# A change to a kernel

A Trainium2 kernel in Tile. Each change is traced through the code before it is run; then its result is given, and at the end why.

## The inputs

From the reference program:

~~~python
D_MODEL = 1024
BATCH = 1
SEQ = 1024
DEPTH = 1
DEC_BATCH = 1
DEC_SEQ = 32
PAST_LEN = 256
CHUNK = 64
HEAD_DIM = 64
H_MLSTM = 4
H_FOX = 8
G_GMLP = 4
D_MLSTM = H_MLSTM * HEAD_DIM
D_FOX = H_FOX * HEAD_DIM
D_GMLP = G_GMLP * HEAD_DIM
D_MIX = D_MLSTM + D_FOX + D_GMLP
MLP_CHUNK = 128
Q_BLOCK = 128
D_FF = ((8 * D_MODEL + 3 * 256 - 1) // (3 * 256)) * 256
IN_SIZES = (D_MLSTM, D_MLSTM, D_MLSTM, D_MLSTM, H_MLSTM, H_MLSTM, D_FOX, D_FOX, D_FOX, H_FOX, D_GMLP, D_GMLP)
N_IN = 4 * D_MLSTM + 2 * H_MLSTM + 3 * D_FOX + H_FOX + 2 * D_GMLP
ALPHA = (2 * DEPTH) ** 0.25
BETA = (8 * DEPTH) ** -0.25
LN_EPS = 1e-5
HN_EPS = 1e-6
FOX_SCALE = HEAD_DIM ** -0.5
kernel_name = "hybrid_mlstm_fox_gmlp_stream_step"
_drawn_inputs = setup_inputs
def setup_inputs(seed: int = 0) -> dict:
    key = jax.random.key(seed)
    ks = jax.random.split(key, 40)
    cnt = [0]
    def nk():
        cnt[0] += 1
        return ks[cnt[0] - 1]
    def nrm(shape, s=1.0):
        return s * jax.random.normal(nk(), shape, jnp.float32)
    def uni(shape, lo, hi):
        return jax.random.uniform(nk(), shape, jnp.float32, lo, hi)
    return {
        'x_prompt': nrm((BATCH, SEQ, D_MODEL)),
        'x_sample': nrm((DEC_BATCH, DEC_SEQ, D_MODEL)),
        'cache_fox_k': nrm((DEPTH, DEC_BATCH, PAST_LEN, H_FOX, HEAD_DIM)),
        'cache_fox_v': nrm((DEPTH, DEC_BATCH, PAST_LEN, H_FOX, HEAD_DIM)),
        'cache_fox_logf': jax.nn.log_sigmoid(3.5 + nrm((DEPTH, DEC_BATCH, PAST_LEN, H_FOX))),
        'state_mlstm_C': nrm((DEPTH, DEC_BATCH, H_MLSTM, HEAD_DIM, HEAD_DIM), 0.5),
        'state_mlstm_n': nrm((DEPTH, DEC_BATCH, H_MLSTM, HEAD_DIM), 0.5),
        'state_mlstm_m': nrm((DEPTH, DEC_BATCH, H_MLSTM)),
        'c_prompt': nrm((BATCH, D_MODEL)),
        'c_sample': nrm((DEC_BATCH, D_MODEL)),
        'w_ada': nrm((DEPTH, D_MODEL, 6 * D_MODEL), 0.5 * D_MODEL ** -0.5),
        'b_ada': nrm((DEPTH, 6 * D_MODEL), 0.05),
        'w_in': nrm((DEPTH, D_MODEL, N_IN), D_MODEL ** -0.5),
        'b_mlstm_i': nrm((DEPTH, H_MLSTM), 0.1),
        'b_mlstm_f': uni((DEPTH, H_MLSTM), 3.0, 6.0),
        'mlstm_norm_g': 1.0 + nrm((DEPTH, D_MLSTM), 0.05),
        'b_fox_f': uni((DEPTH, H_FOX), 2.0, 5.0),
        'gmlp_ln_g': 1.0 + nrm((DEPTH, D_GMLP), 0.05),
        'gmlp_ln_b': nrm((DEPTH, D_GMLP), 0.05),
        'gmlp_ws': nrm((DEPTH, G_GMLP, MLP_CHUNK, MLP_CHUNK), MLP_CHUNK ** -0.5),
        'gmlp_bs': 1.0 + nrm((DEPTH, G_GMLP, MLP_CHUNK), 0.1),
        'w_o': nrm((DEPTH, D_MIX, D_MODEL), BETA * D_MIX ** -0.5),
        'ln1_g': 1.0 + nrm((DEPTH, D_MODEL), 0.05),
        'ln1_b': nrm((DEPTH, D_MODEL), 0.05),
        'w_gate': nrm((DEPTH, D_MODEL, D_FF), D_MODEL ** -0.5),
        'w_up': nrm((DEPTH, D_MODEL, D_FF), D_MODEL ** -0.5),
        'w_down': nrm((DEPTH, D_FF, D_MODEL), BETA * D_FF ** -0.5),
        'ln2_g': 1.0 + nrm((DEPTH, D_MODEL), 0.05),
        'ln2_b': nrm((DEPTH, D_MODEL), 0.05),
    }
def setup_inputs(seed=0):
    import zlib
    import numpy as np
    out = dict(_drawn_inputs(seed))
    spreads = {}
    factors = {'cache_fox_logf': 31.829, 'mlstm_norm_g': 8.0, 'gmlp_bs': 3.118}
    for name, (base, spread) in spreads.items():
        noise = np.random.default_rng([zlib.crc32(name.encode()), seed]).standard_normal(out[name].shape)
        drawn = base * np.exp(spread * noise) if base else spread * noise
        out[name] = __import__('jax').numpy.asarray(drawn.astype(out[name].dtype))
    for name, factor in factors.items():
        out[name] = (out[name] * factor).astype(out[name].dtype)
    return out
~~~

## The kernel

This version passes the check below. Parts that the changes do not touch are left out, as marked.

~~~python
from contextlib import ExitStack
# ... lines 2 to 8 stand in the diff
ALU = mybir.AluOpType
AX = mybir.AxisListType
PSUM = bass.MemoryType.PSUM
DRAM = bass.MemoryType.DRAM
P = 128
# ... lines 14 to 16 left out
T = 1056
NS = 32
# ... lines 19 to 31 left out
HPA = 200
HPU = 3000
MLB = (1, 3, 5, 6, 7)
RESE = "pp"
ORDER = "q0 f0 q1 a f1 a q2 f2 k0 k1p s a q3 f3 a v q4 f4 a q5 f5 o a m0 q6 f6 a m1 q7 m2 f7 a m3"
# ... lines 37 to 48 stand in the diff
ALPHA = 2.0 ** 0.25
LN_EPS = 1e-5
HN_EPS = 1e-6
NEG = -1e30
def weave(*parts):
    parts = list(parts)
    while parts:
        for p in list(parts):
            if next(p, parts) is parts:
                parts.remove(p)
def f(ap):
    return ap.bitcast(F32)
class Kernel:
    def __init__(self, ctx, tc, d):
        self.ctx, self.tc, self.nc, self.d = ctx, tc, tc.nc, d
        self.n = 0
        self.adabufs = 2
        self.phase = "start"
    def pool(self, name, bufs=1, ctx=None, **kw):
        if "space" not in kw:
            kw["reuse_waits"] = "tile"
        return (ctx or self.ctx).enter_context(self.tc.tile_pool(name=name, bufs=bufs, **kw))
    def t(self, pool, shape, dt=F32, tag=None, bufs=None):
        self.n += 1
        kw = {} if bufs is None else {"bufs": bufs}
        return pool.tile(shape, dt, tag=tag, name=f"{self.phase}_{tag}_{self.n}", **kw)
    def load(self, out, in_):
        self.lastload = self.nc.sync.dma_start(out, in_)
        return self.lastload
    def store(self, out, in_):
        self.nc.sync.dma_start(out, in_)
    def weights(self, src, nk, ncol, eng=None, loaded=None):
# ... lines 81 to 83 left out
        for k0 in range(0, nk, step):
            w = step * ncol
            if loaded:
                raw = loaded[k0 // step]
            else:
                raw = self.t(self.wp, [P, 1056], F32, "raw", RAW)
                self.lastraw = self.load(raw[:, :w], src[:, k0 * ncol:k0 * ncol + w])
            hi = self.t(self.wp, [P, 1056], F32R, "whi", WB)
            lo = self.t(self.wp, [P, 1056], F32R, "wlo", WB)
            nc.scalar.copy(hi[:, :w], raw[:, :w])
            (eng or nc.vector).tensor_tensor(lo[:, :w], raw[:, :w], f(hi[:, :w]), ALU.subtract)
# ... lines 95 to 97 left out
    def gemm(self, ps, w, cols, xh, xl, start=True, stop=True, more=False):
        nc = self.nc
        n = len(w)
        for k in range(n):
            hi, lo = w[k][0][:, cols], w[k][1][:, cols]
# ... lines 103 to 105 left out
    def constants(self):
        nc, d = self.nc, self.d
        c = self.cst = self.pool("cst")
        t = lambda shape, tag, dt=F32: self.t(c, shape, dt, tag)
        self.colp = t([P, 92], "colp")
        self.ct = t([P, KT, 2], "ct")
        self.load(self.ct, d["cT"])
        self.ones32 = t([P, 32], "ones32")
# ... lines 114 to 131 stand in the diff
        nc.vector.memset(self.onesm, 1.0 / D)
# ... lines 133 to 141 stand in the diff
        e = t([P, KT, 2], "ce")
        nc.scalar.activation(e, self.ct, AF.Exp, scale=-1.0)
        nc.vector.tensor_scalar(e, e, 1.0, None, ALU.add)
# ... lines 145 to 167 stand in the diff
        pt = ps[:, 256:512]
        for half in range(2):
            nc.tensor.transpose(pt[:, half * P:(half + 1) * P], a[:, half * P:(half + 1) * P], self.ident)
        m = self.t(self.pada, [P, 4], F32, "adam", 2)
        nc.vector.tensor_reduce(m.rearrange("p (h j) -> p h j", h=2), pt.rearrange(
            "p (h g j) -> p h j g", h=2, g=4)[:, :, 0:2, :], AX.X, ALU.add)
        self.ada_end(u, m)
# ... lines 175 to 193 left out
    def h1(self, k, x):
# ... lines 195 to 199 left out
        for g in range(2):
# ... lines 201 to 203 left out
            nc.vector.tensor_tensor(lo[:, k, :], src, f(hi[:, k, :]), ALU.subtract)
        nc.scalar.copy(self.hs[:, k, 0:NS], h[:, S:])
        nc.vector.tensor_tensor(self.hs[:, k, NS:], h[:, S:], f(self.h1t[1][0][:, k, 512:]), ALU.subtract)
# ... lines 207 to 212 left out
    def fm_unit(self, src, evac, groups=(0, 1), eng=None):
        self.phase = "fm"
        w = self.weights(src, KT, P, eng)
        for o, n in self.ranges(groups):
            ps = self.t(self.pg, [P, 512], F32, "g")
            self.gemm(ps[:, :n], w, slice(0, P), *self.h1parts(o, n))
            evac(o, n, ps[:, :n])
    def fm_first(self, src):
        self.phase = "fm"
        parts = [(m, o, n) for o, n in ((0, 512), (512, 272), (784, 272)) for m in range(2)]
        banks = [self.t(p, [P, 512], F32, x) for p, x in
                 ((self.pg, "g"), (self.pg, "g"), (self.pg, "g"), (self.pss, "s"), (self.pss, "s"), (self.po, "o"))]
        a, x, raw = {}, {}, []
        def load(k):
            a[k] = self.ada_load(k, self.p0, "araw", AB)
            x[k] = self.h1_load(k)
        def load_w():
            i = len(raw)
            raw.append(self.t(self.wp, [P, 1056], F32, "raw", RAW))
            self.load(raw[i][:, :1024], src[:, 1024 * i:1024 * i + 1024])
# ... lines 233 to 235 left out
        self.ada(0, self.p0, "araw", AB, self.pt, "t", a[0])
        w = []
        for k in range(KT):
            if k < KT - 1:
# ... lines 240 to 242 left out
                self.ada(k + 1, self.p0, "araw", AB, self.pt, "t", a[k + 1])
            self.h1(k, x[k])
            self.phase = "fm"
            if k % 4 == 0:
                i = k // 4
                w += self.weights(src[:, 1024 * i:1024 * i + 1024], 4, 256, None, [raw[i]])
# ... lines 249 to 253 left out
        for (m, o, n), ps in zip(parts, banks):
# ... lines 255 to 258 left out
        for m in range(2):
            self.store(self.dmqk[:, m], out[m])
    def tm_unit(self, src, ncol, evac, tiles=range(9), eng=None):
        nc = self.nc
        self.phase = "tm"
        w = self.weights(src, KT, ncol, eng)
        for tt in tiles:
            ps = self.t(self.pg, [P, 512], F32, "g")
            for k in range(KT):
# ... lines 268 to 273 left out
                else:
                    if k:
                        nc.tensor.matmul(ps[:32, :ncol], self.hs[:, k, 0:NS], lo, start=False, stop=False)
                    nc.tensor.matmul(ps[:64, :ncol], self.hs[:, k, :], hi, start=k == 0, stop=k == 7)
                    if k == 0:
                        nc.tensor.matmul(ps[:32, :ncol], self.hs[:, k, 0:NS], lo, start=False, stop=False)
            if tt < 8:
                evac(tt, ps, P)
            else:
                tmp = self.t(self.sm, [NS, 264], F32, "tmsum", 1)
# ... lines 284 to 286 left out
                evac(tt, r, NS) if evac != self.evac_gmlp else evac(tt, r, NS, ps)
    def evac_v(self, half):
        nc = self.nc
        def evac(tt, ps, n):
# ... lines 291 to 298 stand in the diff
            self.store(self.d["o_v"][tt * P:(tt + 1) * P, cols], raw)
            hl = self.t(self.sm, [P, 4, 2, 64], F32R, "vhl", 2)
            src = ps[:, :256].rearrange("p (h e) -> p h e", h=4)
            nc.vector.tensor_copy(hl[:, :, 0, :], src)
            nc.vector.tensor_tensor(hl[:, :, 1, :], src, f(hl[:, :, 0, :]), ALU.subtract)
            self.store(self.dv[:, tt, 512 * half:512 * half + 512],
                       f(hl).rearrange("p h two e -> p (h two e)"))
        return evac
    def evac_raw(self, dst):
        nc = self.nc
        def evac(tt, ps, n):
            if tt < 8:
                raw = self.t(self.sm, [P, 256], F32, "traw", 2)
                nc.scalar.copy(raw, ps[:, :256])
                self.store(dst[:, tt, :], raw)
            else:
                self.store(dst[:n, tt, :], ps[:n, :256])
        return evac
    def rstd(self, out, var, eps, sp, tag, bufs=1):
# ... lines 318 to 320 left out
        v = self.t(sp, list(out.shape), F32, tag, bufs)
# ... lines 322 to 324 left out
    def evac_gv(self, tt, ps, n):
# ... lines 326 to 331 left out
        self.rstd(r[:n], mv[:n, 1:2], self.eps5[:n], self.sm, "brt")
        v = self.t(self.sm, [P, 256], F32, "traw", 2)
        nc.vector.tensor_scalar(v[:n], ps[:n, :256], mv[:n, 0:1], r[:n], ALU.subtract, ALU.mult)
        nc.gpsimd.tensor_tensor(v[:n], v[:n], self.rowg[:n, 0:256], ALU.mult)
        nc.gpsimd.tensor_tensor(v[:n], v[:n], self.rowg[:n, 256:512], ALU.add)
        self.store(self.dvn[:n, tt, :], v[:n])
        if tt == 8:
            self.store(self.d["o_vn"], v[:n])
    def evac_qk(self, h):
        nc = self.nc
        def evac(o, n, ps):
            hi = self.t(self.sm, [P, 272], F32R, "qkh", 3)
            lo = self.t(self.sm, [P, 272], F32R, "qkl", 2)
            kr = self.t(self.sm, [P, 272], F32, "qkr", 3)
            nc.scalar.activation(hi[:, :n], ps, AF.Copy, scale=self.qsc)
            nc.vector.scalar_tensor_tensor(lo[:, :n], ps, self.qsc, f(hi[:, :n]), ALU.mult, ALU.subtract)
            nc.gpsimd.tensor_tensor(kr[:, :n], f(hi[:, :n]), f(lo[:, :n]), ALU.add)
            self.store(self.dqh[h, :, o:o + n], f(hi[:, :n]))
# ... lines 350 to 356 stand in the diff
        def evac(o, n, ps):
            r = self.t(self.sm, [P, 272], F32, "qkr", 3)
            nc.scalar.activation(r[:, :n], ps, AF.Copy, scale=scale)
            self.store(self.dmqk[:, i, o:o + n], r[:, :n])
        return evac
    def gates(self):
        self.phase = "gates"
        nc, d = self.nc, self.d
        ctx = ExitStack()
        gp = self.pool("gates", ctx=ctx)
# ... lines 367 to 385 left out
        self.store(d["o_lf"].rearrange("(j p) h -> p j h", p=P), ls[:, 0:8, 4:12])
        self.store(d["o_lfs"], ls[:NS, 8, 4:12])
# ... lines 388 to 396 left out
        for j0 in (0, 4, 8):
            nj = min(4, 9 - j0)
            ps = self.t(self.pt, [P, 512], F32, "t")
            for j in range(nj):
                o = ps[:96, j * P:(j + 1) * P]
                nc.tensor.matmul(o, gs[:, j0 + j, :], self.tri, start=True, stop=False)
                nc.tensor.matmul(o, gl[:, j0 + j, :], self.ident, start=False, stop=True)
# ... lines 404 to 408 left out
        for j in range(8):
# ... lines 410 to 413 left out
            nc.vector.tensor_tensor(fr[64:72, 5, :], ft[64:72], f(fr[64:72, 4, :]), ALU.subtract)
            nc.vector.tensor_scalar(fr[64:72, 0:2, :], f(fr[64:72, 4:6, :]), -1.0, None, ALU.mult)
            nc.gpsimd.memset(f(fr[64:72, 2:4, :]), 1.0)
            self.store(self.dfs[:, :, j * P:(j + 1) * P], f(fr[64:72]))
        nc.vector.tensor_copy(self.sf[64:72, :], rb[64:72, 8, 0:NS])
# ... lines 419 to 443 left out
        nc.vector.tensor_copy(me[:, 8:9], M[:, 8, NS - 1:NS])
        self.store(d["o_m"], m0[:, 8:9])
        mes = t([4, 1], "mes")
        nc.vector.tensor_tensor(mes, me[:, 8:9], b[:, 8, NS - 1:NS], ALU.add)
        self.store(d["o_ms"], mes)
# ... lines 449 to 452 left out
        nc.vector.tensor_tensor(d0, m0x, me, ALU.subtract)
        self.store(self.dd0, d0)
        self.store(self.dM, M)
# ... lines 456 to 458 left out
        nc.vector.tensor_tensor(rs[32:36, 1:], m0x[:, 1:].unsqueeze(2).to_broadcast([4, 8, P]), M[:, 1:], ALU.subtract)
        nc.vector.scalar_tensor_tensor(rs[64:68], M, -1.0, b, ALU.mult, ALU.subtract)
        nc.vector.tensor_tensor(rs[96:100], rb[0:4], me.unsqueeze(2).to_broadcast([4, 9, P]), ALU.subtract)
        for j0 in (0, 4, 8):
            nj = min(4, 9 - j0)
            ps = self.t(self.pt, [P, 512], F32, "t")
            for j in range(nj):
                nc.tensor.transpose(ps[:, j * P:(j + 1) * P], rs[:, j0 + j, :], self.ident)
# ... lines 467 to 469 left out
        ctx.close()
# ... lines 471 to 485 left out
    def mlstm(self, j):
        self.phase = "mlstm"
# ... lines 488 to 512 left out
        self.phase = "mlstm"
        lean = self.nextm > 4
        w = mb if lean else t([P, 4, P], "mw")
        for h in range(4):
            nc.vector.scalar_tensor_tensor(w[:L, h, :L], mb[:L, h, :L], col[:L, 0, h:h + 1],
                                           self.maskbig[:L, :L], ALU.subtract, ALU.max)
# ... lines 519 to 525 left out
        self.phase = "mlstm"
        kt = self.t(self.pt, [P, 512], F32, "t")
        for i in range(2):
            nc.tensor.transpose(kt[:L, i * P:(i + 1) * P], qk[:, 2 + i, :L], self.ident)
        kw = t([P, 4, 64], "mkw")
        nc.vector.tensor_tensor(kw[:L], kt[:L, :256].rearrange("p (h e) -> p h e", h=4),
                                col[:L, 3, :].unsqueeze(2).to_broadcast([L, 4, 64]), ALU.mult)
        yield
        self.phase = "mlstm"
# ... lines 535 to 539 left out
        if j:
# ... lines 541 to 543 left out
            nc.vector.tensor_tensor(tot[:L], qi[:L, :260].rearrange("p (h e) -> p h e", h=4),
                                    col[:L, 1, :].unsqueeze(2).to_broadcast([L, 4, 65]), ALU.mult)
# ... lines 546 to 549 left out
        self.phase = "mlstm"
# ... lines 551 to 562 left out
        if j >= 7:
            oc, on = ("o_C", "o_n") if j == 7 else ("o_Cs", "o_ns")
            for a in range(2):
                r = slice(64 * a, 64 * a + 64)
                self.store(self.d[oc][r], C[r, :, 65 * a:65 * a + 64])
                self.store(self.d[on][r].unsqueeze(2), C[r, :, 65 * a + 64:65 * a + 65])
        yield
        self.phase = "mlstm"
# ... lines 571 to 574 left out
        bc = lambda x: x[:L].unsqueeze(2).to_broadcast([L, 4, 64])
# ... lines 576 to 581 left out
        nc.vector.tensor_tensor(hm[:L], hm[:L], bc(mu), ALU.subtract)
# ... lines 583 to 588 left out
        self.rstd(rs[:L], var[:L], self.eps6[:L], mx, "mrt")
# ... lines 590 to 592 left out
        self.phase = "mlstm"
        self.to_mix(hm.rearrange("p h e -> p (h e)"), j, L, 0, mx)
    def to_mix(self, x, j, L, k0, pool, bank=None):
        nc = self.nc
        ps = bank or self.t(self.pt, [P, 512], F32, "t")
        for i in range(2):
            nc.tensor.transpose(ps[:, i * P:i * P + L], x[:L, i * P:(i + 1) * P], self.ident[:L, :L])
# ... lines 600 to 603 left out
        self.store(self.dmix[c][:, k0:k0 + 2, o:o + L], s[:, :, :L])
    def evac_gmlp(self, tt, ps, n, bank=None):
# ... lines 606 to 620 left out
    def fox(self, h, chunks):
        self.phase = "fox"
# ... lines 623 to 626 left out
        b = self.foxbufs
        k1 = t([P, nk], F32R, "k1", b[0])
        qp = t([P, nq], F32R, "qp", b[1])
        k2 = t([68, nk], F32R, "k2", b[2])
# ... lines 631 to 639 left out
        self.load(f(k2[0:64]), self.dql[h, 64:128, :nk])
        self.load(f(k2[64:68]), self.dfs[h, 0:4, :nk])
        self.load(f(v), self.dv[:, :nb, h * P:(h + 1) * P])
        for tiles in chunks:
            o = tiles[0] * P - q0
            n = len(tiles) * P
            yield from self.fox_chunk(h, tiles, nk, n, k1, k2, qp[:, o:o + n], q2[:, o:o + n], v)
    def mixer_pool(self, name, ctx, bufs, **kw):
        self.mx = self.pool(name, ctx=ctx, **kw)
# ... lines 649 to 655 stand in the diff
        t = lambda shape, dt, tag, bufs: self.t(mx, shape, dt, tag, bufs)
        probs = []
        for i in tiles:
            n = (i + 1) * P
# ... lines 660 to 663 left out
            sums = self.t(mx, [P, 2], F32, "fsm", 3)
            pr = t([P, W], F32, "p", b[4])
            banks = []
            for x, (lo, hi) in enumerate(cuts):
# ... lines 668 to 670 left out
                nc.tensor.matmul(s[:, :w], q2[:, qc], k2[:, lo:hi], start=False, stop=True)
                if hi == n:
                    nc.vector.tensor_tensor_reduce(s[:, :w], s[:, :w], self.maskw[:, 512 - w:], -1.0,
                                                   mxs[:, 0:1] if x else -NEG, ALU.add, ALU.min, mxs[:, x:x + 1])
# ... lines 675 to 678 left out
            for x, (lo, hi) in enumerate(cuts):
                nc.scalar.activation(pr[:, lo:hi], banks[x][:, :hi - lo], AF.Exp, bias=m,
                                     scale=-1.0 if hi == n else 1.0, accum_out=sums[:, x:x + 1])
            if len(cuts) > 1:
                nc.vector.tensor_tensor(sums[:, 0:1], sums[:, 0:1], sums[:, 1:2], ALU.add)
            nc.vector.reciprocal(sums[:, 0:1], sums[:, 0:1])
            if FP[tiles[0] // 4]:
                nc.scalar.activation(pr[:, :n], pr[:, :n], AF.Copy, scale=sums[:, 0:1])
            else:
                nc.vector.tensor_scalar(pr[:, :n], pr[:, :n], sums[:, 0:1], None, ALU.mult)
            probs.append(pr)
            yield
            self.phase = "fox"
# ... lines 692 to 694 left out
        order = [0] + list(range(full, nb)) + list(range(1, full))
        step = 512 // nq
        held = None
        for x in range(0, nb, step):
            ps = self.t(self.pt, [P, 512], F32, "t")
            ph = t([P, 512], F32R, "pth", nph)
            pl = t([P, 512], F32R, "ptl", 2)
            at, blocks = 0, []
            for b in order[x:x + step]:
                first = max(0, b - tiles[0])
                for y in range(first, len(tiles)):
                    nc.tensor.transpose(ps[:, at + (y - first) * P:at + (y - first + 1) * P],
                                        probs[y][:, b * P:(b + 1) * P], self.ident)
                blocks.append((b, first * P, slice(at, at + nq - first * P)))
                at += nq - first * P
            nc.scalar.copy(ph[:, :at], ps[:, :at])
            nc.vector.tensor_tensor(pl[:, :at], ps[:, :at], f(ph[:, :at]), ALU.subtract)
            for b, lo, r in blocks:
# ... lines 713 to 719 left out
            self.phase = "fox"
        if held is not None:
            nc.tensor.matmul(o[:, :nq], v[:, 0, :], held[:, :nq], start=False, stop=True)
        tmp = t([64, nq], F32, "fo", 1)
# ... lines 724 to 727 left out
        o = tiles[0] * P - GO[c]
        self.store(self.dmix[c][64 * (h % 2):64 * (h % 2) + 64, 2 + h // 2, o:o + nq], r[:, :nq])
    def fox_sample(self):
        self.phase = "foxs"
# ... lines 732 to 738 stand in the diff
        nc.vector.tensor_copy(lp[:, :, 64:72], lf)
        ps = self.t(self.pt, [P, 512], F32, "t")
        for j in range(2):
            nc.tensor.matmul(ps[:96, j * P:(j + 1) * P], lp[:, j, :], self.tri, start=True, stop=True)
        fr = t([72, 2, N], "p", self.foxbufs[4])
# ... lines 744 to 746 left out
        nc.vector.tensor_scalar(F[:, PAST:], self.sf[64:72, :], F[:, PAST - 1:PAST], None, ALU.add)
        nc.vector.tensor_scalar(fr[64:72, 1, :], F, -1.0, None, ALU.mult)
        self.store(self.dsf, fr[64:72])
        q = t([66, 8, NS], "q2", self.foxbufs[1])
# ... lines 751 to 758 stand in the diff
        self.load(vc, d["cache_v"])
        for g in range(2):
            hs = slice(4 * g, 4 * g + 4)
            kc = t([66, 4, PAST], "k1", self.foxbufs[0])
# ... lines 763 to 766 left out
            for x in range(4):
                r = slice(32 * x, 32 * x + 32)
                nc.tensor.matmul(s[r, :PAST], q[:, 4 * g + x, :], kc[:, x, :], start=True, stop=True)
                nc.tensor.matmul(s[r, PAST:N], q[:, 4 * g + x, :], kn[:, 4 * g + x, :], start=True, stop=True)
            nc.vector.tensor_tensor(s[:, PAST:N], s[:, PAST:N], self.smask, ALU.add)
# ... lines 772 to 774 left out
            pr = t([P, N], "p", self.foxbufs[4])
# ... lines 776 to 778 left out
            ps = self.t(self.pt, [P, 512], F32, "t")
            for b in range(3):
                w = P if b < 2 else NS
                nc.tensor.transpose(ps[:w, b * P:(b + 1) * P], pr[:, b * P:b * P + w], self.ident)
            pT = t([P, 3, P], "pth", self.foxbufs[5])
            nc.scalar.copy(pT[:, 0:2, :].rearrange("p b q -> p (b q)"), ps[:, 0:256])
            nc.scalar.copy(pT[0:NS, 2, :], ps[0:NS, 256:384])
            o = self.t(self.po, [P, 512], F32, "o")
            for x in range(4):
                h = 4 * g + x
                r = slice(64 * (x % 2), 64 * (x % 2) + 64)
# ... lines 790 to 796 stand in the diff
            self.store(self.dmix[1][:, 2 + 2 * g:4 + 2 * g, 512:544], res)
    def ln_begin(self, eng, pivot=True, early=False):
        st = {"eng": eng, "pivot": pivot, "sum": False, "order": range(KT)}
        if early:
# ... lines 801 to 808 left out
    def ln_pivot(self, st, z, sl, pool=None, tag="t"):
        nc = self.nc
        ps = self.t(pool or self.pt, [P, 512], F32, tag)
# ... lines 812 to 814 left out
        nc.vector.tensor_tensor(z[:, 0, sl], z[:, 0, sl], st["pv"][:, sl], ALU.subtract)
# ... lines 816 to 829 left out
    def ln_stats(self, st, sl):
        nc = self.nc
        n = sl.stop - sl.start
        pm = self.t(self.pt, [P, 512], F32, "t")[:, :n]
        more = st.get("more", [])
        for i, x in enumerate([st["zs"][:, sl]] + [x for x, _ in more]):
            nc.tensor.matmul(pm, self.onesm, x, start=i == 0, stop=i == len(more))
        pq = self.t(self.pt, [P, 512], F32, "t")[:, :n]
        for i, x in enumerate([st["qs"][:, sl]] + [x for _, x in more]):
            nc.tensor.matmul(pq, self.onesm, x, start=i == 0, stop=i == len(more))
# ... lines 840 to 842 left out
        nc.vector.scalar_tensor_tensor(v, pq, self.epsa, v, ALU.add, ALU.subtract)
# ... lines 844 to 858 left out
    def wo_mix(self, c, ks, cuts=None):
        self.phase = f"wo{c}"
        nc = self.nc
        for a, b in cuts or MM[c]:
            for k in ks:
# ... lines 864 to 866 left out
                nc.vector.tensor_tensor(self.hl[c][a][:, k], r, f(self.hh[c][a][:, k]), ALU.subtract)
# ... lines 868 to 871 left out
    def wo(self, c, st, cuts, eng, res=None):
        self.phase = f"wo{c}"
# ... lines 874 to 878 left out
        for m in range(KT):
# ... lines 880 to 883 left out
            ps = [self.t(self.pg, [P, 512], F32, "g") for _ in cuts]
# ... lines 885 to 893 left out
    def sublayer_end(self, c, z, m, ps, gate, st, a, b):
        sl = slice(a, b)
        pivot = st and st["pivot"]
        if pivot and m:
            self.nc.gpsimd.tensor_tensor(z[:, m, sl], z[:, m, sl], st["pv"][:, sl], ALU.subtract)
# ... lines 899 to 906 left out
    def ln1(self, c, st, a, b):
        self.phase = f"lna{c}"
        nc, z, hh, hl, sl = self.nc, self.z[c], self.hh[c][a], self.hl[c][a], slice(a, b)
        r, e = self.ln_stats(st, sl)
        for k in range(KT):
            yield
            self.phase = f"lna{c}"
            zk = z[:, k, sl]
            nc.vector.tensor_tensor(zk, zk, e, ALU.subtract)
# ... lines 916 to 920 left out
            if c:
                self.store(self.dh[:, k, sl], h)
            nc.scalar.copy(hh[:, k], h)
            nc.vector.tensor_tensor(hl[:, k], h, f(hh[:, k]), ALU.subtract)
    def ln1_res(self, c):
        self.phase = f"lna{c}"
# ... lines 927 to 945 left out
    def up(self, c, j, act, pool, cuts, w=None):
        self.phase = f"up{c}"
# ... lines 948 to 950 left out
        for a, b in cuts:
            ps = []
            for i in range(2):
                p = self.t((self.pg, self.pu)[i], [P, 512], F32, self.utag[i])[:, :b - a]
# ... lines 955 to 957 left out
                if i == 0:
                    yield
                    self.phase = f"up{c}"
# ... lines 961 to 966 left out
            nc.vector.tensor_tensor(s, ps[0], s, ALU.mult)
            nc.vector.tensor_tensor(s, ps[1], s, ALU.mult)
            nc.scalar.copy(ah[:, a:b], s)
            self.lastal = nc.vector.tensor_tensor(al[:, a:b], s, f(ah[:, a:b]), ALU.subtract)
# ... lines 971 to 984 stand in the diff
        whole = [self.t(self.ph, [P, 4352], F32R, x, 1) for x in ("ah", "al")]
        self.T = [[x[:, i:i + 2176].rearrange("p (k n) -> p k n", k=4) for x in whole] for i in (0, 2176)]
        a, b = slice(0, 272), slice(272, 544)
        def rows(k):
            x, y = ((self.t(self.px, [P, 544], F32, "c", 2) for _ in range(2)) if k % 2 else
                    (f(self.t(self.px, [P, 544], F32R, z, 1)) for z in ("w2h", "w2l")))
# ... lines 991 to 995 left out
        for k in range(4):
            self.phase = "sup"
            x, y = ahead[k]
            with self.tc.issue_after(self.lastal.ins):
                tt(y[:, b], y[:, b], x[:, b], ALU.subtract)
                tt(x[:, b], x[:, a], x[:, b], ALU.subtract)
                stt(x[:, a], x[:, a], -1.0, y[:, b], ALU.mult, ALU.subtract)
                stt(y[:, a], x[:, a], -1.0, y[:, a], ALU.mult, ALU.subtract)
            for z, (h, l) in zip((x, y), self.T):
                nc.scalar.copy(h[:, k], z)
                tt(l[:, k], z, f(h[:, k]), ALU.subtract)
# ... lines 1007 to 1009 left out
    def corner_store(self):
        for i, x in enumerate(self.whole):
            self.store(self.dx[:, i], f(x[:, 0:4, 256:512]))
    def corner_load(self):
        for i, x in enumerate(self.whole):
            self.load(f(x[:, 0:4, 256:512]), self.dx[:, i])
    def sup_operand0(self):
        nc = self.nc
        tt, stt = nc.vector.tensor_tensor, nc.vector.scalar_tensor_tensor
        self.T0 = ([self.t(self.pT, [P, 4, 512], F32R, x, 1) for x in ("th", "tl")],
                   [self.t(self.pT, [P, 4, 256], F32R, x, 1) for x in ("uh", "ul")])
        a, b = slice(0, 256), slice(256, 512)
        ys = [f(self.t(self.px, [P, 512], F32R, "w2h", 1)), f(self.t(self.px, [P, 512], F32R, "w2l", 1)),
              self.t(self.px, [P, 512], F32, "c", 1), self.t(self.px, [P, 512], F32, "raw2", 1)]
        (th, tl), (uh, ul) = self.T0
        for k in range(4):
            self.phase = "sup"
            x, y = self.t(self.p2, [P, 544], F32, "sil", SIL)[:, :512], ys[k]
            for q, o in ((k, x), (k + 4, y)):
                nc.scalar.activation(o, self.z[0][:, q], AF.Identity, bias=self.modcol("sh2", q)[0],
                                     scale=self.modcol("sc2", q)[0])
            tt(y[:, b], y[:, b], x[:, b], ALU.subtract)
            tt(x[:, b], x[:, a], x[:, b], ALU.subtract)
            stt(x[:, a], x[:, a], -1.0, y[:, b], ALU.mult, ALU.subtract)
            stt(y[:, a], x[:, a], -1.0, y[:, a], ALU.mult, ALU.subtract)
            nc.scalar.copy(th[:, k], x)
            tt(tl[:, k], x, f(th[:, k]), ALU.subtract)
            nc.scalar.copy(uh[:, k], y[:, b])
            tt(ul[:, k], y[:, b], f(uh[:, k]), ALU.subtract)
            yield
        yield
        self.phase = "sup"
        h, l = self.whole
        for k in range(4):
            nc.scalar.copy(h[:, k, b], ys[k][:, a])
            tt(l[:, k, b], ys[k][:, a], f(h[:, k, b]), ALU.subtract)
        yield
    def sup(self, c, j, act, pool):
        self.phase = f"sup{c}"
# ... lines 1049 to 1053 left out
        raw = [self.t(self.wp, [P, 1056], F32, "raw", RAW)[:, :1024] for _ in range(2)]
        raw.append(self.t(self.px, [P, 512], F32, "raw2", 1))
        self.load(raw[0], self.d["w_gu"][j][:, :1024])
        self.load(raw[1], self.dp[j].rearrange("p b n -> p (b n)"))
        self.lastraw = self.load(raw[2], self.d["w_gu"][j][:, 1536:])
        lo, hi = slice(0, 512), slice(512, 1024)
        def split(h, l, x):
            nc.scalar.copy(h, x)
            tt(l, x, f(h), ALU.subtract)
            return [(h[:, k * P:k * P + P], l[:, k * P:k * P + P]) for k in range(x.shape[1] // P)]
        big = lambda x: split(*(self.t(self.wp, [P, 1056], F32R, y, WB)[:, :1024] for y in ("whi", "wlo")), x)
        w1 = big(raw[0])
        add = (nc.vector if c else nc.gpsimd).tensor_tensor
        add(raw[0][:, lo], raw[0][:, lo], raw[1][:, hi], ALU.add)
        add(raw[0][:, hi], raw[0][:, hi], raw[0][:, lo], ALU.add)
        w3 = big(raw[0])
        w4 = big(raw[1])
        w2 = split(*(self.t(self.px, [P, 512], F32R, x, 1) for x in ("w2h", "w2l")), raw[2])
# ... lines 1072 to 1079 left out
        def bank():
            self.nbank += 1
            i = self.nbank % 2
            return self.t((self.pg, self.pu)[i], [P, 512], F32, self.utag[i])[:, :n]
        prod = lambda ps, w, x, start=True: self.gemm(ps, w, slice(0, P), *x, start, True, not start)
        small = lambda: self.t(self.p2, [P, 272], F32, "tmp", 4)[:, :n]
        part = lambda: self.t(self.px, [P, 272], F32, "u", 2) if c else small()
        ct = self.t(self.px, [P, 2 * n], F32, "c", 1 + c)
# ... lines 1088 to 1099 left out
        self.phase = f"sup{c}"
# ... lines 1101 to 1118 left out
        self.lastal = tt(al, ct, f(ah), ALU.subtract)
        yield
        self.phase = f"sup{c}"
    def last_weights(self, dst, units):
# ... lines 1123 to 1126 left out
        for i, (hi, lo) in zip(units, dst):
            raw = self.t(self.wp, [P, 1056], F32, "raw", RAW)
            self.load(raw[:, :w], self.d["w_dn"][i][:, j0 * 256:(j0 + nj) * 256])
            nc.scalar.copy(hi, raw[:, :w])
            (nc.gpsimd if LWE else nc.vector).tensor_tensor(lo, raw[:, :w], f(hi), ALU.subtract)
            out[i] = [(hi[:, k * 256:(k + 1) * 256], lo[:, k * 256:(k + 1) * 256]) for k in range(nj)]
        return out
    def pivot(self, c):
        st = self.ln_begin(self.nc.gpsimd, early=True)
        st["pivot"] = False
        self.phase = f"dn{c}"
        for a, b in MM[c]:
            self.ln_pivot(st, self.z[c], slice(a, b), self.pg, "g")
            for m in range(1, KT):
                z = self.z[c][:, m, a:b]
                st["eng"].tensor_tensor(z, z, st["pv"][:, a:b], ALU.subtract)
        return st
    def down(self, c, g, act, cuts, st=None, kept=None):
        j0, nj = GROUPS[g]
        for m in st["order"] if st else range(KT):
            self.phase = f"dn{c}"
# ... lines 1148 to 1151 left out
            for a, b in cuts:
                p = self.t((self.pg, self.pu)[m % 2], [P, 512], F32, self.utag[m % 2])
# ... lines 1154 to 1156 left out
    def ln2_end(self, c, st, a, b):
        self.phase = f"lnb{c}"
        nc, z = self.nc, self.z[c]
        r, e = self.ln_stats(st, slice(a, b))
        for k0, k1 in ((0, 4), (4, 6), (6, 7), (7, 8)):
            zk = z[:, k0:k1, a:b]
            for x, op in ((e, ALU.subtract), (r, ALU.mult)):
                nc.vector.tensor_tensor(zk, zk, x.unsqueeze(1).to_broadcast([P, k1 - k0, b - a]), op)
            for k in range(k0, k1):
# ... lines 1166 to 1168 left out
                if k % 2 or k >= 6:
                    self.store(self.d["o_yT"][q:k + 1, :, GO[c] + a:GO[c] + b].rearrange("k p n -> p k n"),
                               z[:, q:k + 1, a:b])
    def ln2(self, c, st, a, b):
        self.phase = f"lnb{c}"
        nc, z = self.nc, self.z[c]
        r, e = self.ln_stats(st, slice(a, b))
        for k in range(KT):
            yield
            self.phase = f"lnb{c}"
            zk = z[:, k, a:b]
            g, o = self.colp[:, 64 + k:65 + k], self.colp[:, 72 + k:73 + k]
            nc.vector.tensor_tensor(zk, zk, e, ALU.subtract)
# ... lines 1182 to 1184 left out
            if k % 2 or k0 == k and k >= 6 and c:
                self.store(self.d["o_yT"][k0:k + 1, :, GO[c] + a:GO[c] + b].rearrange("k p n -> p k n"),
                           z[:, k0:k + 1, a:b])
    def mixers(self):
        self.fox_sample()
        for h in range(8):
# ... lines 1191 to 1194 left out
            weave(*parts)
    def run(self):
# ... lines 1197 to 1205 left out
        self.dvn = t([P, 9, 256], "dvn")
        self.dfs = t([8, 6, S], "dfs")
        self.dsf = t([8, 2, PAST + NS], "dsf")
        self.dM = t([4, 9, P], "dM")
# ... lines 1210 to 1220 stand in the diff
        s3 = ExitStack()
        self.pss = self.pool("pss", NB[2], ctx=s3, space=PSUM)
        self.po = self.pool("po", 1, ctx=s3, space=PSUM)
        self.wp = self.pool("wp")
        self.constants()
        s1, s6 = ExitStack(), ExitStack()
        self.p1 = self.pool("p1", ctx=s1, side="right")
        self.sm = self.pool("sm", 2, ctx=s1, side="right")
        p1a = self.pool("p1a", ctx=s6, side="right")
        self.h1t = [[self.t(p, [P, KT, n], F32R, x) for x in ("h1h", "h1l")] for p, n in zip((p1a, self.p1), GN)]
        self.hs = self.t(self.p1, [P, KT, 2 * NS], F32R, "hs")
# ... lines 1232 to 1239 left out
        self.p0 = self.pada = self.pool("p0", ctx=s0)
        self.c32 = self.t(self.cst, [P, KT, 32], F32, "c32")
        nc.vector.memset(self.c32, 0.0)
        nc.vector.tensor_copy(self.c32[:, :, 0:2], self.cs)
        self.fm_first(w2[0])
        s0.close()
        after = ExitStack()
# ... lines 1247 to 1250 left out
        for g in range(4):
            nc.gpsimd.tensor_tensor(self.wsp[:, g, :], self.wsp[:, g, :], self.tri, ALU.mult)
        sl = ExitStack()
        self.pl = self.pada = self.pool("pl", ctx=sl)
        w1 = d["w_in_v"]
        rest = list(range(16, 20)) + list(range(8, 16))
        def more(n):
            for u in rest[:n]:
                self.ada(u, self.pl, "late", 1, self.pt, "t")
# ... lines 1260 to 1288 left out
        for x in ORDER.split():
            if x[0] in "fm" and HPA:
                with tc.high_priority(HPA):
                    weave(*[iter(emit(y)) for y in x.split("+")])
            else:
                weave(*[iter(emit(y)) for y in x.split("+")])
# ... lines 1295 to 1300 left out
        self.ph = self.pool("ph", ctx=s8)
# ... lines 1302 to 1309 left out
        for h in range(QD, PRE):
            self.fm_unit(w3[2 + h], self.evac_qk(h), (1,))
        s6.close()
        self.wo_mix(0, self.KORDER[6:], MM[0][:1])
# ... lines 1314 to 1320 stand in the diff
            self.wo(0, st, (cut,), nc.vector)
        self.operand(0, self.ph)
        for a, b in MM[0]:
# ... lines 1324 to 1333 stand in the diff
        self.mixers()
        s7.close()
        s5 = ExitStack()
        pa = self.pool("pa0", ctx=s5)
        s9 = ExitStack()
        self.pT = self.pool("pT", ctx=s9)
        self.px = self.pool("px", ctx=s9)
        self.pu, self.utag = self.pg, "gg"
# ... lines 1342 to 1344 left out
        for g, (j0, nj) in enumerate(GROUPS):
            if g == WOB:
                s4.close()
                s3.close()
                self.pu, self.utag = self.pool("pu", 3, space=PSUM), "gu"
# ... lines 1350 to 1355 stand in the diff
                stb = self.ln_begin(nc.gpsimd)
                self.wo(1, stb, MM[1], nc.vector, pb)
                self.operand(1, pb)
                def norm():
                    for a, b in MM[1]:
                        yield from self.ln1(1, stb, a, b)
                def fill():
                    for j in range(j0 + 2, j0 + nj):
                        yield from self.up(0, j, act, pa, FC[0])
# ... lines 1365 to 1377 stand in the diff
                self.corner_load()
            self.down(0, g, act, FC[0])
            if g == WOB - 2:
                st = self.pivot(0)
# ... lines 1382 to 1390 left out
        self.px = self.pool("px1")
# ... lines 1392 to 1397 left out
        for g, (j0, nj) in enumerate(GROUPS):
            for j in range(j0 + (g > 0), min(j0 + nj + (g < last), FF - TS)):
                if j >= SJ:
                    weave(self.sup(1, j, act, pa))
                    norm(2)
                    continue
                if j == 2:
                    weave(operand)
# ... lines 1406 to 1418 left out
        lw = [self.up_weights(j) for j in range(FF - TS, FF)]
        for half, (a, b) in enumerate(MM[1][::-1]):
            for j, lwj in zip(range(FF - TS, FF), lw):
                weave(self.up(1, j, (act, act2)[half], pa, ((a, b),), lwj))
# ... lines 1423 to 1430 left out
            else:
                weave(self.ln2(1, st, a, b))
def build(tc, d):
    with ExitStack() as ctx:
        Kernel(ctx, tc, d).run()
_OUTS = {
    "o_yT": (8, 128, 1056), "o_kT": (8, 64, 1056), "o_v": (1024, 512), "o_vs": (32, 512),
# ... lines 1438 to 1440 left out
def _layout(inputs):
    import numpy as np
# ... lines 1443 to 1450 left out
    wa = g["w_ada"][0].reshape(1024, 6, 8, 128)
# ... lines 1452 to 1454 left out
    a["w_ada"] = units(wa, 256)
    ba = g["b_ada"][0].reshape(6, 8, 128)
    ba = np.concatenate([np.stack([ba[p], ba[q]], axis=1).reshape(16, 128) for p, q in pairs] + [ba[2], ba[5]], axis=0)
    cols = [ba.T]
    for n in ("ln1_g", "ln1_b", "ln2_g", "ln2_b"):
        cols.append(g[n][0].reshape(8, 128).T)
    cols.append(g["gmlp_bs"][0].T)
    cols.append(np.zeros((128, 8), ba.dtype))
    a["colp"] = np.concatenate(cols, axis=1)
# ... lines 1464 to 1485 left out
def _collect(r):
    import numpy as np
# ... lines 1488 to 1492 left out
    out = (y[None, :1024], y[None, 1024:], k[None, None, :1024], v, r["o_lf"].reshape(1, 1, 1024, 8),
           *state(r["o_C"], r["o_n"], r["o_m"]),
           k[None, None, 1024:], r["o_vs"].reshape(1, 1, 32, 8, 64), r["o_lfs"].reshape(1, 1, 32, 8),
           *state(r["o_Cs"], r["o_ns"], r["o_ms"]), r["o_vn"].reshape(1, 1, 32, 256))
    return tuple(np.ascontiguousarray(z) for z in out)
def program(arrays):
    import concourse.bacc as bacc
# ... lines 1500 to 1513 left out
~~~

## The check

Each version is built for the chip and then run in the instruction-level simulator with its race detector on. The run must end, and the outputs must be finite and agree with the reference within bounds. A version can fail by a data race, a semaphore race, a deadlock, NaN or inf, wrong values, a read of memory that it has not written, or a refusal by the build. The simulator fills memory that was never written with NaN and refuses most reads of bytes that still belong to an earlier tile. Tile gives a tile its slot at its first write; tiles of one tag take their slots in the order in which the code first writes them, while other ready work may be reordered; a deadlock over slots is found when the kernel is built.

## Change 1, to the kernel above

~~~diff
--- before.py
+++ after.py
@@ -2,7 +2,7 @@
 import concourse.bass as bass
 import concourse.tile as tile
 from concourse import mybir
-from concourse.masks import make_causal_mask, make_identity, make_upper_triangular
+from concourse.masks import make_identity, make_upper_triangular
 F32 = mybir.dt.float32
 F32R = mybir.dt.float32r
 AF = mybir.ActivationFunctionType
@@ -37,12 +37,12 @@
 GENG = (0, 1, 1, 0)
 FC = (((0, 512),), MM[1])
 FP = (0, 1)
-MX1 = (1, 1, 1, 1, 3, 2)
+MX1 = (2, 1, 1, 1, 3, 2)
 RAW = 3
 WB = 3
 FF = 22
 SJ = 3
-SJ0 = 3
+SJ0 = 4
 SE0 = 18
 SIL = 1
 TS = 1
@@ -114,18 +114,17 @@
         nc.vector.memset(self.ones32, 1.0)
         nc.scalar.preload_act_table_set("natural_log_exp_and_others")
         self.one = self.ones32[:, 0:1]
-        self.eps5 = t([P, 1], "eps5")
+        four = t([P, 4], "four")
+        self.eps5 = four[:, 0:1]
         nc.vector.memset(self.eps5, LN_EPS)
-        self.epsa = t([P, 1], "epsa")
+        self.epsa = four[:, 1:2]
         nc.vector.memset(self.epsa, LN_EPS / ALPHA ** 2)
-        self.eps6 = t([P, 1], "eps6")
+        self.eps6 = four[:, 2:3]
         nc.vector.memset(self.eps6, HN_EPS)
         self.ident = t([P, P], "ident")
         make_identity(nc, self.ident)
         self.tri = t([P, P], "tri")
         make_upper_triangular(nc, self.tri)
-        self.maskneg = t([P, P], "maskneg")
-        make_causal_mask(nc, self.maskneg, NEG)
         self.maskbig = t([P, P], "maskbig")
         nc.vector.tensor_scalar(self.maskbig, self.tri, NEG, -NEG, ALU.mult, ALU.add)
         self.onesm = t([P, P], "onesm")
@@ -133,9 +132,11 @@
         self.ones8 = t([P, P], "ones8")
         nc.vector.memset(self.ones8, 1.0 / P)
         self.smask = t([P, NS], "smask")
-        for q in range(4):
-            nc.vector.tensor_copy(self.smask[32 * q:32 * q + 32, :], self.maskneg[0:32, 0:NS])
-        self.qsc = t([P, 1], "qsc")
+        nc.vector.tensor_tensor(self.smask[0:32], self.tri[0:32, 0:NS], self.ident[0:32, 0:NS], ALU.subtract)
+        nc.vector.tensor_scalar(self.smask[0:32], self.smask[0:32], NEG, None, ALU.mult)
+        for q in range(1, 4):
+            nc.vector.tensor_copy(self.smask[32 * q:32 * q + 32, :], self.smask[0:32, 0:NS])
+        self.qsc = four[:, 3:4]
         nc.vector.memset(self.qsc[0:64, :], 0.125)
         nc.vector.memset(self.qsc[64:128, :], 1.0)
         self.cs = t([P, KT, 2], "cs")
@@ -145,23 +146,32 @@
         nc.vector.reciprocal(e, e)
         nc.vector.tensor_tensor(self.cs, self.ct, e, ALU.mult)
         self.mod = t([P, 24, 2, 2], "mod")
-        self.qks = t([P, 8, NS], "qks")
-        self.vs = t([NS, 512], "vs")
         self.sf = t([72, NS], "sf")
     def ada_load(self, u, pool, tag, bufs):
         self.phase = "ada"
         raw = self.t(pool, [P, 2048], F32, tag, bufs)
         self.load(raw, self.d["w_ada"][u])
         return raw
+    def ada_pieces(self, u, where):
+        self.phase = "ada"
+        pool, tags = where
+        n = 2048 // len(tags)
+        raw = [self.t(pool, [P, n], F32, x, 1) for x in tags]
+        for i, x in enumerate(raw):
+            self.load(x, self.d["w_ada"][u][:, n * i:n * i + n])
+        self.ada(u, None, None, 1, self.pg, "g", raw)
     def ada(self, u, pool, tag, bufs, ppool, ptag, loaded=None):
         raw = loaded if loaded is not None else self.ada_load(u, pool, tag, bufs)
+        if not isinstance(raw, list):
+            raw = [raw]
+        n = 8 // len(raw)
         self.phase = "ada"
         nc = self.nc
         ps = self.t(ppool, [P, 512], F32, ptag)
         with self.tc.high_priority(HPU):
             for k in range(KT):
                 r = slice(32 * (k % 4), 32 * (k % 4) + 32)
-                nc.tensor.matmul(ps[r, :256], self.c32[:, k, :], raw[:, k * 256:(k + 1) * 256],
+                nc.tensor.matmul(ps[r, :256], self.c32[:, k, :], raw[k // n][:, k % n * 256:k % n * 256 + 256],
                                  start=k < 4, stop=k >= 4)
         a = self.t(self.pada, [P, 272], F32, "tmp", self.adabufs)[:, :256]
         nc.scalar.copy(a, ps[:, :256])
@@ -291,8 +301,8 @@
             nc.vector.tensor_copy(self.G[:n, tt, 8 * half:8 * half + 8], ps[:n, 256:264])
             cols = slice(256 * half, 256 * half + 256)
             if tt == 8:
-                nc.vector.tensor_copy(self.vs[:, cols], ps[:n, :256])
-                self.store(self.d["o_vs"][:, cols], self.vs[:, cols])
+                self.store(self.d["o_vs"][:, cols], ps[:n, :256])
+                self.store(self.dvs[:, cols], ps[:n, :256])
                 return
             raw = self.t(self.sm, [P, 256], F32, "traw", 2)
             nc.scalar.copy(raw, ps[:, :256])
@@ -350,7 +360,7 @@
             self.store(self.dql[h, :, o:o + n], f(lo[:, :n]))
             self.store(self.d["o_kT"][h, :, o:o + n], kr[64:, :n])
             if o + n == T:
-                nc.gpsimd.tensor_copy(self.qks[:, h, :], kr[:, n - NS:n])
+                self.store(self.dqs[:, h], kr[:, n - NS:n])
         return evac
     def evac_mqk(self, i, scale):
         nc = self.nc
@@ -649,7 +659,8 @@
         self.foxbufs = bufs
         self.maskw = self.t(self.mx, [P, 512], F32, "maskw", 1)
         self.nc.gpsimd.memset(self.maskw[:, 0:384], 0.0)
-        self.nc.gpsimd.tensor_copy(self.maskw[:, 384:512], self.maskneg)
+        self.nc.gpsimd.tensor_tensor(self.maskw[:, 384:512], self.tri, self.ident, ALU.subtract)
+        self.nc.gpsimd.tensor_scalar(self.maskw[:, 384:512], self.maskw[:, 384:512], NEG, None, ALU.mult)
     def fox_chunk(self, h, tiles, W, nq, k1, k2, qp, q2, v):
         nc, mx, b = self.nc, self.mx, self.foxbufs
         nb = tiles[-1] + 1
@@ -732,7 +743,7 @@
         nc, d = self.nc, self.d
         t = lambda shape, tag, bufs=1, dt=F32: self.t(self.mx, shape, dt, tag, bufs)
         N = PAST + NS
-        lf = t([P, 2, 8], "lfc")
+        lf = t([P, 2, 8], "fo")
         self.load(lf, d["cache_lf"])
         lp = t([P, 2, 96], "q2", self.foxbufs[1])
         nc.gpsimd.memset(lp, 0.0)
@@ -751,8 +762,10 @@
         kn = t([66, 8, NS], "qp", self.foxbufs[1])
         for x in (q, kn):
             nc.vector.memset(x[64:66], 1.0)
-        nc.vector.tensor_copy(kn[0:64], self.qks[64:128])
-        nc.vector.tensor_copy(q[0:64], self.qks[0:64])
+        self.load(kn[0:64], self.dqs[64:128])
+        self.load(q[0:64], self.dqs[0:64])
+        vs = t([NS, 512], "k2", self.foxbufs[2])
+        self.load(vs, self.dvs)
         self.load(kn[64:65], self.dsf[:, 1, PAST:].unsqueeze(0))
         self.load(q[65:66], self.dsf[:, 0, PAST:].unsqueeze(0))
         vc = t([P, 2, 512], "v", self.foxbufs[3])
@@ -790,7 +803,7 @@
                 oc = slice(32 * (x // 2), 32 * (x // 2) + 32)
                 for b in range(3):
                     w = P if b < 2 else NS
-                    vv = vc[:, b, 64 * h:64 * h + 64] if b < 2 else self.vs[:, 64 * h:64 * h + 64]
+                    vv = vc[:, b, 64 * h:64 * h + 64] if b < 2 else vs[:, 64 * h:64 * h + 64]
                     nc.tensor.matmul(o[r, oc], vv, pT[:w, b, 32 * x:32 * x + 32], start=b == 0, stop=b == 2)
             res = t([P, 2, NS], "fo")
             nc.scalar.copy(res, o[:, :64].rearrange("p (i q) -> p i q", i=2))
@@ -971,14 +984,14 @@
             yield
             self.phase = f"up{c}"
     def sums(self, after=None):
-        i = self.nsum
+        i, o = self.nsum, self.sumorder
         self.nsum += 1
         blocks = lambda j: self.d["w_gu"][j].rearrange("p (b n) -> p b n", b=4)
-        if i < FF:
+        if i < len(o):
             with self.tc.issue_after((after or self.lastload).ins):
-                self.store(self.dp[i], blocks(i)[:, 2:3].to_broadcast([P, 2, 512]))
-        if SJ <= i - 1 < FF:
-            self.nc.gpsimd.dma_start(self.dp[i - 1], blocks(i - 1)[:, 0:4:3], accum_op=ALU.add)
+                self.store(self.dp[o[i]], blocks(o[i])[:, 2:3].to_broadcast([P, 2, 512]))
+        if 0 <= i - 1 < len(o):
+            self.nc.gpsimd.dma_start(self.dp[o[i - 1]], blocks(o[i - 1])[:, 0:4:3], accum_op=ALU.add)
     def sup_operand(self):
         nc = self.nc
         tt, stt = nc.vector.tensor_tensor, nc.vector.scalar_tensor_tensor
@@ -1210,11 +1223,14 @@
         self.dd0 = t([4, 9], "dd0")
         self.nbank = 0
         self.dx = t([P, 2, 4, 256], "dx")
+        self.dqs = t([P, 8, NS], "dqs")
+        self.dvs = t([NS, 512], "dvs")
         self.dh = t([P, KT, GN[1]], "dh")
         self.dp = {j: t([P, 2, 512], f"dp{j}") for j in range(SJ, FF)}
         self.T = []
         self.nextm = 4
-        self.nsum = SJ
+        self.nsum = 0
+        self.sumorder = [*range(SJ0, FF), *range(SJ, SJ0)]
         self.dmix = [t([P, KT, GN[c]], f"dmix{c}") for c in range(2)]
         self.pg = self.pool("pg", NB[0], space=PSUM)
         self.pt = self.pool("pt", NB[1], space=PSUM)
@@ -1314,7 +1330,6 @@
         self.wo_mix(0, self.KORDER, MM[0][1:])
         s7 = ExitStack()
         self.pn = self.pool("pn", ctx=s7)
-        pq = self.pool("pq", ctx=s7)
         self.ln_consts()
         st = self.ln_begin(nc.gpsimd)
         for cut in MM[0]:
@@ -1324,10 +1339,7 @@
             weave(self.ln1(0, st, a, b))
         for h in range(PRE, 8):
             self.fm_unit(w3[2 + h], self.evac_qk(h), (1,))
-            self.ada(16 + h, pq, "late", 2, self.pt, "t")
         self.ln1_res(0)
-        self.sums()
-        self.sums()
         s1.close()
         s4 = ExitStack()
         self.mixer_pool("mx1", s4, MX1, side="right")
@@ -1350,6 +1362,8 @@
                 self.pn = self.pool("pn2", side="right")
                 pb = self.pb = self.pool("pb", side="right")
                 weave(self.up(0, j0 + 1, act, pa, FC[0]))
+                while self.nsum <= len(self.sumorder):
+                    self.sums(self.lastraw)
                 self.operand(1, pb)
                 with tc.issue_after(self.lastz.ins):
                     self.wo_mix(1, self.KORDER)
@@ -1365,13 +1379,15 @@
                 weave(fill(), norm())
                 continue
             for j in range(j0 + (g > 0), j0 + nj + (g < last)):
-                if j and self.nsum <= FF:
+                if j and self.nsum <= len(self.sumorder):
                     self.sums(self.lastraw)
                 if j < SJ0:
                     weave(self.up(0, j, act, pa, FC[0]))
+                    self.ada_pieces(20 + j, ((self.pT, ("th",)), (self.pT, ("tl",)), (self.pT, ("uh", "ul")),
+                                             (self.px, ("w2h", "w2l", "c", "raw2")))[j])
+                    if j == SJ0 - 1:
+                        weave(self.sup_operand0())
                 else:
-                    if j == SJ0:
-                        weave(self.sup_operand0())
                     weave(self.sup(0, j, act, pa))
             if g == WOB - 1:
                 s9.close()
~~~

### Trace

**Step 1. The hunks, in order.**
- Imports: `make_causal_mask` dropped.
- `MX1`: first entry 1 to 2, so tag "k1" of pool mx1 gets two slots. `SJ0`: 3 to 4.
- Constants: `eps5`, `epsa`, `eps6`, `qsc` become columns 0..3 of tile "four". `maskneg`, `qks` and `vs` go. `smask` is built from `tri` and `ident`.
- `ada_pieces` is new (tags th, tl, uh, ul, w2h, w2l, c, raw2; PSUM pg "g"). `ada` indexes a list.
- `evac_v`, `evac_qk`: stores to DRAM `dvs` and `dqs`.
- `mixer_pool`: `maskw` from `tri - ident`.
- `fox_sample`: `lf` in tag "fo", `vs` in tag "k2", `kn` and `q` loaded from `dqs`.
- `sums`: an order list, starting at 0; two early calls removed, a draining loop added at WOB.
- `run`: pool pq and its `ada(16 + h)` calls removed; `ada_pieces(20 + j)` and `sup_operand0` placed at the end of the j loop.

**Step 2. The four columns.** Do the column memsets cover every read? `four[:, 0:1]`, `[:, 1:2]` and `[:, 2:3]` are set on 128 partitions, and `[:, 3:4]` on 0:64 and 64:128. Readers slice `self.eps5[:n]`, `self.eps6[:L]`, or pass the column whole as a [P, 1] fp32 scalar at a 4-byte address. `self.one = self.ones32[:, 0:1]` is the same kind of operand. Every byte has a writer before use.

**Step 3. The masks.** Is `(tri - ident) * NEG` the old causal mask? `tri` serves as the inclusive prefix-sum matrix in `matmul(o, gs[...], self.tri)`, so its diagonal is 1. The difference is 1 for column > row and 0 elsewhere, which gives -1e30 above the diagonal and -0.0 elsewhere. Adding -0.0 changes no score, and no inf arises. For `smask`, both inputs start at partition 0, so the Vector hang condition of two SBUF inputs in different quadrants (the Trainium skill, VectorE page) is not met; the copies to 32, 64 and 96 have one input. `maskw` is computed on GpSimd from SBUF only, and the in-place second operation keeps each partition on its own core. Tile orders it after the writes of `tri` and `ident`, and columns 0:384 still get 0.0.

**Step 4. `evac_v` stores `ps` by DMA.** Is it PSUM, which no DMA reaches? For tt == 8 the call is `evac(tt, r, NS)`, while the bank itself goes only to `evac_gmlp` as a fourth argument. `evac_raw` in the passing kernel does `self.store(dst[:n, tt, :], ps[:n, :256])` with that same `r`, a form the build accepted, so `r` is in SBUF. Both halves write `dvs[:, 0:256]` and `[:, 256:512]`, so all 512 columns exist before the load.

**Step 5. `dqs`.** Who writes the eight heads? `evac_qk(h)` stores `kr[:, n - NS:n]` ([128, 32]) when `o + n == T`, that is, in group 1. Heads PRE..7 run `fm_unit(..., (1,))` before `self.mixers()`, and QD..PRE-1 run just above. Earlier heads come from hidden lines, which fed `qks` through the same condition. The loads take partitions 64:128 for k (`o_kT` also takes `kr[64:]`) and 0:64 for q. `dqs` is a Tile DRAM tile, so load after store is ordered by semaphore. The memsets of 64:66 touch other partitions.

**Step 6. Slots in `fox_sample`.** Can "fo", "k2" or "k1" form a cycle? `lf` is read by the copy into `lp`; its next "fo" tile is `res` of g=0, which comes after `lp`, `fr`, `q` and the matmuls. No earlier step needs `res`. `vs` holds the only "k2" slot until the last `vv` matmul of g=1; head 0's k2 follows in code, and nothing in `fox_sample` waits on head 0. `kn` holds the only "qp" slot in just this way. Size: `vs` is 2048 B per partition, under 4096 B for k2 at nk = 1024. "k1" with two slots takes `kc` of g=0 and g=1, then head 0's k1 after g=0 releases. No cycle is seen.

**Step 7. `ada_pieces` by hand.** j=0: "th", one tile of 2048; `n = 8`, so k=0..7 read `raw[0]` at k*256. j=2: uh and ul of 1024; `n = 4`, and k=5 reads `raw[1][:, 256:512]`, file columns 1280:1536, equal to 5*256. j=3: four of 512; `n = 2`, and k=7 reads `raw[3][:, 256:512]`, columns 1792:2048. Tag sizes match: th is 4*512, uh is 4*256, w2h 512, c 512, raw2 512. All declare one buffer, as `sup_operand0` does, and `ct` for c=0 declares `1 + c` = 1. The next writers of th, tl, uh, ul and the px tags come in `sup_operand0`, after the matmuls that read them. `fm_first` passes single tiles, which become lists of one. The operands are fp32 on both sides.

**Step 8. Are units 20..23 ready when read, and is `sup_operand0` still early enough?** `rest` covers 16..19 and 8..15, and `fm_first` covers 0..7, so 20..23 remain. They were done before `ln1_res(0)` and are now done in j=0..3. `_layout` puts `ba[2]` and then `ba[5]` last, so the last four units are the second gate, which serves `down`. `sup_operand0` reads `self.z[0]`, and `down(0, g)` changes z; it already ran in iteration j=3, so j=3 has to lie before the first `down` for the passing kernel to be right. All four units therefore precede it. `ln1_res` and the line that sets `self.pada` are left out; whether either matters is not shown.

**Step 9. The operand of up(3).** `sup_operand0` overwrites `h[:, k, 256:512]` of `self.whole`. Does up(3) read the overwritten half? The code runs `weave(self.up(0, 3, ...))` first, then the operand; Tile keeps write after read. `sup` starts at j=4, and `corner_load` restores at WOB-1 as before.

**Step 10. `sums`.** The order is 4..21, then 3: 19 entries. j=1: i=0 stores dp[4]. j=2: i=1 stores dp[5], accumulates dp[4]. j=4: i=3 stores dp[7], accumulates dp[6]; then sup(0, 4) reads dp[4], done two trips earlier. A middle trip j=10: i=9 stores dp[13], accumulates dp[12]. The drain runs while nsum <= 19: i=18 stores dp[3] and accumulates dp[21]; i=19 accumulates dp[3] only, and `i < len(o)` guards the store. Chunk 1's sup(1, 3) comes later. The DMA page warns that an accumulate beside another access loses data; Tile's semaphores order store, accumulate and load on each dp tile. `lastraw` exists at j=1 from up(0, 0).

**Step 11. Space.** k1 adds 4096 B; maskneg 512, qks 1024, vs 2048, the small columns and lfc roughly 160 go. The net is a few hundred bytes while mx1 lives beside pT and px, and pq's 16 KiB is gone earlier. The total cannot be formed from the printed lines.

**Step 12. Weighing.** No printed line yields a fault. The riskiest new access is the load of `vs` and `dqs` through DRAM, closed by the tracked DRAM tiles and by all eight heads being emitted before `self.mixers()`. Residual risk lies in the small space growth and in the hidden `ln1_res` and `pada` lines. The forecast is that the version will pass.

Verdict before the run: it passes the check (chance of passing: 80 in 100).

### Result

The version passed the check.

## Why change 1 passed

A near version produced NaN or inf:

~~~text
NonfiniteError: start_dp3_16_72 has 131072 nan elements, 100%
~~~

From that version to this one:

~~~diff
--- before.py
+++ after.py
@@ -1363,4 +1363,6 @@
                 pb = self.pb = self.pool("pb", side="right")
                 weave(self.up(0, j0 + 1, act, pa, FC[0]))
+                while self.nsum <= len(self.sumorder):
+                    self.sums(self.lastraw)
                 self.operand(1, pb)
                 with tc.issue_after(self.lastz.ins):
~~~

The rule, from the code: every `dp[j]` that `sup` loads must first be stored and accumulated by `sums`. `sumorder` is 4..21 and then 3, 19 entries, so 20 calls are needed: i=18 stores `dp[3]`, i=19 accumulates it. The calls in the j loop come from trips that reach `if j and self.nsum <= len(self.sumorder)`. The `g == WOB` branch ends in `continue` and makes none of those calls, so the count can stop short. `while self.nsum <= len(self.sumorder)` makes the missing calls there, before chunk 1 reaches `sup(1, 3)`, which loads `self.dp[j]`.

The near version differs only by lacking those two lines. Its message, `start_dp3_16_72 has 131072 nan elements, 100%`, fits: 128 × 2 × 512 = 131072, the whole tile. Had i=18 run, its store would have filled the tile; all NaN means the 19th call was not made before the read. `GROUPS` and `WOB` are not printed, so the exact shortfall cannot be counted. The failing read is likely the load in `sup(1, 3)`; the message does not name it.

The passing kernel put 3 first in the order and called `sums` twice before the loop, so `dp[3]` was complete early. The new order puts it last, and only the drain reaches it.

On a chip. No chip run of this version is shown, and a pass in the simulator leaves that open.

The trace in hindsight. The forecast was right. Step 10 decided it: "i=18 stores dp[3] and accumulates dp[21]; i=19 accumulates dp[3] only". Recounted, that holds, as does the order of 19 entries. It did not ask how many calls the loop makes without the drain; the near run shows only that fewer than 19 come before the read. Step 12 named the `vs` and `dqs` loads as riskiest; the passing run carried them out without a fault, and no near version singles them out. Step 4 rests on the unseen definition of `r`, step 8 on unseen `GROUPS`, `pada` and `ln1_res`, and step 11 on an unformed total and a padded size for small tiles. The pass settles the doubts about space and slots, for this build.

To carry over. When a change reorders a list served one entry per call, count the calls made before each entry's first reader, skipping branches that leave by `continue`, and check that a drain serves the entry now placed last.
